# A change to a kernel

A Trainium2 kernel in raw Bass. Each change is traced through the code before it is run; then its result is given, and at the end why.

## The inputs

From the reference program:

~~~python
D_MODEL = 1024
BATCH = 1
SEQ = 256
DEPTH = 2
DEC_BATCH = 1
DEC_SEQ = 256
PAST_LEN = 128
GRID_W = 64
Q_BLOCK = 128
ROPE_THETA = 10000.0
EPS = 1e-6
N_HEADS_A = 8
N_KV_HEADS_A = 2
HEAD_DIM_A = 64
N_HEADS_B = 8
QK_NOPE_DIM = 64
QK_ROPE_DIM = 32
V_DIM_B = 64
Q_LORA = 256
KV_LORA = 128
WIDTH_A = N_HEADS_A * HEAD_DIM_A
WIDTH_B = N_HEADS_B * V_DIM_B
D_MIX = WIDTH_A + WIDTH_B
KV_WIDTH_A = N_KV_HEADS_A * HEAD_DIM_A
D_IN = WIDTH_A + 2 * KV_WIDTH_A + Q_LORA + KV_LORA + QK_ROPE_DIM
D_FF = 2816
CONV_W = 3
N_MOD = 6
kernel_name = "hybrid_gqa_mla_convffn_encoder"
_drawn_inputs = setup_inputs
def setup_inputs(seed: int = 0) -> dict:
    key = jax.random.key(seed)
    ks = jax.random.split(key, 24)
    f32 = jnp.float32
    def nrm(k, shape, scale):
        return jax.random.normal(k, shape, f32) * scale
    def gain(k, shape):
        return 1.0 + 0.02 * jax.random.normal(k, shape, f32)
    return {
        "x_prompt": nrm(ks[0], (BATCH, SEQ, D_MODEL), 1.0),
        "x_sample": nrm(ks[1], (DEC_BATCH, DEC_SEQ, D_MODEL), 1.0),
        "c_prompt": nrm(ks[2], (BATCH, D_MODEL), 1.0),
        "c_sample": nrm(ks[3], (DEC_BATCH, D_MODEL), 1.0),
        "w_ada": nrm(ks[4], (DEPTH, D_MODEL, N_MOD * D_MODEL), 0.02),
        "b_ada": nrm(ks[5], (DEPTH, N_MOD * D_MODEL), 0.01),
        "g_attn": gain(ks[6], (DEPTH, D_MODEL)),
        "w_in": nrm(ks[7], (DEPTH, D_MODEL, D_IN), D_MODEL ** -0.5),
        "g_q_a": gain(ks[8], (DEPTH, HEAD_DIM_A)),
        "g_k_a": gain(ks[9], (DEPTH, HEAD_DIM_A)),
        "g_cq": gain(ks[10], (DEPTH, Q_LORA)),
        "w_uq": nrm(ks[11], (DEPTH, Q_LORA, N_HEADS_B * (QK_NOPE_DIM + QK_ROPE_DIM)), Q_LORA ** -0.5),
        "g_ckv": gain(ks[12], (DEPTH, KV_LORA)),
        "w_ukv": nrm(ks[13], (DEPTH, KV_LORA, N_HEADS_B * (QK_NOPE_DIM + V_DIM_B)), KV_LORA ** -0.5),
        "g_out_a": gain(ks[14], (DEPTH, WIDTH_A)),
        "g_out_b": gain(ks[15], (DEPTH, WIDTH_B)),
        "w_o": nrm(ks[16], (DEPTH, D_MIX, D_MODEL), D_MIX ** -0.5),
        "g_ffn": gain(ks[17], (DEPTH, D_MODEL)),
        "w_up": nrm(ks[18], (DEPTH, D_MODEL, 2 * D_FF), D_MODEL ** -0.5),
        "conv_w": nrm(ks[19], (DEPTH, CONV_W, 2 * D_FF), CONV_W ** -0.5),
        "conv_b": nrm(ks[20], (DEPTH, 2 * D_FF), 0.01),
        "w_down": nrm(ks[21], (DEPTH, D_FF, D_MODEL), D_FF ** -0.5),
        "g_final": gain(ks[22], (D_MODEL,)),
    }
def setup_inputs(seed=0):
    import zlib
    import numpy as np
    out = dict(_drawn_inputs(seed))
    spreads = {}
    factors = {'g_attn': 8.0,
     'g_q_a': 8.0,
     'g_k_a': 8.0,
     'g_cq': 8.0,
     'g_ckv': 6.842,
     'g_out_a': 7.082,
     'g_out_b': 7.209,
     'g_ffn': 5.532,
     'conv_b': 8.0,
     'g_final': 2.821}
    for name, (base, spread) in spreads.items():
        noise = np.random.default_rng([zlib.crc32(name.encode()), seed]).standard_normal(out[name].shape)
        drawn = base * np.exp(spread * noise) if base else spread * noise
        out[name] = __import__('jax').numpy.asarray(drawn.astype(out[name].dtype))
    for name, factor in factors.items():
        out[name] = (out[name] * factor).astype(out[name].dtype)
    return out
~~~

## The kernel

This version passes the check below. Parts that the changes do not touch are left out, as marked.

~~~python
from contextlib import ExitStack
import concourse.bass as bass
import numpy as np
from concourse import mybir
F32 = mybir.dt.float32
F32R = mybir.dt.float32r
ALU = mybir.AluOpType
ACT = mybir.ActivationFunctionType
AX_X = mybir.AxisListType.X
P = 128
D_MODEL = 1024
DEPTH = 2
SEQ = 256
NSEQ = 2
T = NSEQ * SEQ
TT = T // P
KD = D_MODEL // P
# ... lines 18 to 21 left out
HD = 64
KV_HEADS = 2
NOPE = 64
ROT = 32
# ... lines 26 to 29 left out
FT = D_FF // P
N_MOD = 6
# ... lines 32 to 41 left out
SLOT = 1024
RING = 4
GROUPS = [8, 8, 6]
# ... lines 45 to 55 left out
SLOTS = _at
assert sum(GROUPS) == FT
PC_GATTN = 0
PC_GFFN = PC_GATTN + KD
PC_GOUT = PC_GFFN + KD
PC_GCQ = PC_GOUT + KD
PC_GCKV = PC_GCQ + 2
PC_BADA = PC_GCKV + 1
PC_CW = PC_BADA + N_MOD * KD
PC_CB = PC_CW + 3 * 2 * FT
NPC = PC_CB + 2 * FT
SHIFT_A, SCALE_A, GATE_A, SHIFT_F, SCALE_F, GATE_F = range(N_MOD)
PAIRS = [("a", s, (p, p + 4)) for s in range(NSEQ) for p in range(4)]
PAIRS += [("b", s, (h, h + 1)) for s in range(NSEQ) for h in range(0, HEADS, 2)]
NP = len(PAIRS)
NA = NP // 2
def pair_tile(j):
    group, _, heads = PAIRS[j]
# ... lines 74 to 79 left out
QK_BLOCKS = [(0, 0, 8), (1, 8, 2)]
# ... lines 81 to 84 left out
ADA_RING = 4
STREAMED = (2, 3)
N_PE = KD * len(STREAMED)
STREAM_ENDS = [4 * a + 3 for a in range(len(STREAMED))]
DVE_SLOTS = [(n, j) for n in range(len(ORDER)) if n not in STREAMED for j in range(KD)]
K_PE = KD + KD // 2
# ... lines 91 to 121 left out
    at = ADA_SLOT_AT[k - ADA_RING]
# ... lines 123 to 162 left out
    return use
HALF_BANKS = (4, 5, 2)
# ... lines 165 to 171 stand in the diff
        def sem(name):
            return ctx.enter_context(nc.semaphore(name))
        def put(name, shape, dt=F32, at=None):
            size = 4 * int(np.prod(shape[1:]))
            if at is None:
                at = base[0]
                base[0] += (size + 31) // 32 * 32
            return nc.alloc_sbuf_tensor_at(name, shape, dt, offset=at)
# ... lines 180 to 183 left out
        at_act = base[0]
# ... lines 185 to 189 left out
        ada_raw = put("ada_raw", [P, 4, SLOT])
        c_all = put("c_all", [P, NSEQ, SLOT])
        ada_prod = put("ada_prod", [P, SLOT])
        at_proj = base[0]
# ... lines 194 to 196 left out
        rstd = put("rstd", [P, TT])
        root = put("root", [P, TT])
        ssum = put("ssum", [P, T])
        mod = put("mod", [P, DEPTH, N_MOD, KD, NSEQ])
        cact = put("cact", [P, KD, NSEQ])
        par = put("par", [P, DEPTH, NPC])
# ... lines 203 to 205 left out
        ident = put("ident", [P, P])
        ones = put("ones", [P, P])
        eps = put("eps", [P, 1])
# ... lines 209 to 211 left out
        st_lat = put("st_lat", [P, 2, 8])
        st_qk = put("st_qk", [P, 2, 40])
        st_o = put("st_o", [P, 2, 8])
        nmx = put("nmx", [P, NP, 4])
        rsum = put("rsum", [P, NP, 4])
# ... lines 217 to 223 stand in the diff
        qn = put("qn", [P, HEADS // 2, T], at=at_h)
        qr = put("qr", [P, HEADS // 2, T], at=at_h + 8192)
# ... lines 226 to 237 left out
        ka_t = put("ka_t", [P, T], at=at_att + 18432)
        ssq_b = put("ssq_b", [P, T], at=at_att + 18432)
# ... lines 240 to 256 stand in the diff
        def stream_sums(a):
# ... lines 258 to 261 left out
        ps = ctx.enter_context(nc.psum_tensor("ps", [P, 8, 512], F32))
        def qk_stat(r, h0, nh):
            return st_qk[:, r, :].rearrange("p (t h) -> p t h", t=TT)[:, :, h0:h0 + nh]
# ... lines 265 to 275 left out
            return cg_sg[:, L, 1]
# ... lines 277 to 289 stand in the diff
        loaded = sem("loaded")
# ... lines 291 to 297 left out
        ada_landed = [sem(f"ada_landed{j}") for j in range(4)]
        ada_used = sem("ada_used")
        ada_streamed = sem("ada_streamed")
        c_padded = sem("c_padded")
# ... lines 302 to 304 left out
        c_ready = sem("c_ready")
        c_rows_ready = sem("c_rows_ready")
# ... lines 307 to 309 left out
        ssum_ready = sem("ssum_ready")
# ... lines 311 to 317 stand in the diff
        sq_q = sem("sq_q")
        lat_sq = sem("lat_sq")
# ... lines 320 to 324 left out
        qk_root = sem("qk_root")
# ... lines 326 to 363 left out
        def wait_full(eng, L, key, plus=0):
            eng.wait_ge(full[bank(key)], n_use(L, key) + 1 + plus)
        def wait_free(eng, L, key, plus=0):
# ... lines 367 to 382 left out
        def _(sp):
# ... lines 384 to 439 stand in the diff
            for n in range(RING, DEPTH * SLOTS):
# ... lines 441 to 445 left out
            for s, k0, k1 in stores:
                c = slice(s * SEQ, (s + 1) * SEQ)
                sp.wait_ge(y_done, KD * s + k1)
                sp.dma_start(y_t[:, k0:k1, c], x[:, k0:k1, c]).then_inc(stored, 16)
            sp.wait_ge(stored, 16 * len(stores))
        @block.gpsimd
        def _(pool):
            nc.gpsimd.memset(ones[:], 1.0)
            nc.gpsimd.memset(eps[:], EPS)
# ... lines 455 to 461 stand in the diff
                c = slice(q * SLOT // 4, (q + 1) * SLOT // 4)
# ... lines 463 to 522 left out
        def _(pe):
            mm = nc.tensor.matmul
            pe.sem_inc(slot_free, RING - 1)
            def slot(L, s):
                pe.wait_ge(split_done, L * SLOTS + s + 1)
# ... lines 528 to 536 left out
            def norm_sums(n, s):
                pe.wait_ge(ssum_ready, 2 * (n - 1) + s + 1)
                for t in range(2):
                    last = mm(ps[:, 6 + s, SEQ + t:SEQ + t + 1], ssum[:, (2 * s + t) * P:(2 * s + t + 1) * P], ones[:, 0:1],
# ... lines 541 to 547 stand in the diff
                last.then_inc(roots_full, 1)
# ... lines 549 to 607 left out
                    last.then_inc(full[bank(key)], 1)
# ... lines 609 to 626 stand in the diff
                for half in range(2):
# ... lines 628 to 650 stand in the diff
                    return product(out, [r[:, k, t * P:t * P + P] for r in (h_hi, h_lo)], w, first, last, release)
                if L == 0:
                    for k in range(KD):
# ... lines 654 to 666 stand in the diff
                            j = slot(L, S_IN + S_CHUNK[0] + k // 2)
# ... lines 668 to 787 left out
                def prob_transposes(j):
                    if j == 0:
                        for p in (1, 2):
                            pe.wait_ge(free[bank(("key", p))], n_use(L, ("key", p)) + 1)
                    pe.wait_ge(pt_ready, NP * L + j)
                    pe.wait_ge(rows_scaled, NP * L + j + 1)
                    for u in range(2):
                        for q in range(2):
                            for k in range(2):
                                last = nc.tensor.transpose(ps[:, PT_BANK + u, k * SEQ + q * P:k * SEQ + q * P + P],
                                                           prob[:, j % 2, 2 * u + q, k * P:k * P + P], ident[:])
                                if j == 0 and u + q + k == 0:
                                    last.then_inc(slot_free, 1)
                    last.then_inc(pt_full, 1)
# ... lines 802 to 832 left out
                def group_spread(n):
                    pe.wait_ge(group_root, 3 * L + n + 1)
                    for t in GROUP_TILES[n]:
                        at = (t - GROUP_TILES[n][0]) * P
                        last = mm(ps[:, SUM_BANK[n], at:at + P], st_o[:, 0, GROUP_AT[n] + t:GROUP_AT[n] + t + 1].broadcast_to([P, P]),
                                  ident[:], start=True, stop=True)
# ... lines 839 to 845 stand in the diff
                    for r in range(2):
                        k = K_PE + 2 * h + r
                        pe.wait_ge(ada_landed[k % 4], 16 * (k // 4 + 1))
# ... lines 849 to 862 left out
                for i in range(NP + 3):
# ... lines 864 to 875 left out
                        expand_keys(3)
# ... lines 877 to 886 stand in the diff
                        group_sums(0)
# ... lines 888 to 953 left out
        def _(act):
            A = nc.scalar.activation
            prepared = [0]
            def prepare(func):
                n = prepared[0]
                prepared[0] += 1
# ... lines 960 to 967 stand in the diff
                c = slice(s * SEQ, (s + 1) * SEQ)
                if k0 == 0:
                    act.wait_ge(mod_ready, max(ADA_NUMBER[(L, sc)], ADA_NUMBER[(L, sh)]) + 1)
                for k in range(k0, k1):
                    act.wait_ge(xn_ready, 16 * n + 8 * s + k + 1)
                    A(h_hi[:, k, c], xn[:, k % 4, c], ACT.Identity, bias=mod[:, L, sh, k, s:s + 1]).then_inc(h_hi_ready, 1)
            def square(n, e):
# ... lines 975 to 981 left out
                A(sq_x[:, e % 2, c], x[:, m, c], ACT.Square).then_inc(sq_ready, 1)
# ... lines 983 to 1009 left out
            def split_hi(L, s):
                n = L * SLOTS + s
                if n < DEPTH * SLOTS:
                    hi_slot(n % RING, n, 16 * (n // RING + 1))
            def group_roots(L, n):
# ... lines 1015 to 1019 left out
                A(st_o[:, 0, at], st_o[:, 1, at], ACT.Exp, scale=-0.5).then_inc(group_root, 1)
            def output_hi(L, e):
                k, c, hi, _ = event(e)
                act.wait_ge(on_ready, N_EVENTS * L + e + 1)
                nc.scalar.copy(hi, o_t[:, k, c]).then_inc(on_hi_ready, 1)
# ... lines 1025 to 1065 stand in the diff
                    split_hi(L, s)
# ... lines 1067 to 1073 stand in the diff
                      scale=par[:, L, PC_GCQ + i:PC_GCQ + i + 1]).then_inc(ct_hi_ready, 1)
                def take_keys_values(b):
                    wait_full(act, L, ("kv", b))
                    kv2 = ps[:, b, :].rearrange("p (t c) -> p t c", t=2)
                    A(sq_k[:, 2 * b:2 * b + 2, :], kv2[:, :, 0:P], ACT.Square).then_inc(qk_sq, 1)
                    nc.scalar.copy(va[:, 2 * b:2 * b + 2, :, 0:HD],
                                   kv2[:, :, P:2 * P].rearrange("p t (g d) -> p t g d", g=2)).then_inc(va_ready, 1)
                for t in range(TT):
                    wait_full(act, L, ("proj", 0, t))
                    A(sq_qk[:, t, :], ps[:, t, :], ACT.Square).then_inc(qk_sq, 1)
# ... lines 1084 to 1088 left out
                for t in range(TT):
                    wait_full(act, L, ("proj", 1, t))
                    A(junk[:, 0:Q_LORA], ps[:, 4 + t, 0:Q_LORA], ACT.Square, scale=Q_LORA ** -0.5,
                      accum_out=st_lat[:, 0, t:t + 1])
                    nc.scalar.drain()
# ... lines 1094 to 1100 stand in the diff
                    latent_hi(i)
                take_keys_values(1)
                def take_nope(p):
                    key = ("uq", p)
                    wait_full(act, L, key)
                    A(qn[:, p, :], ps[:, bank(key), :], ACT.Identity, scale=QK_B ** -0.5).then_inc(free[bank(key)], 1)
# ... lines 1107 to 1113 stand in the diff
                latent_hi(2)
                split_hi(L, S_WO)
# ... lines 1116 to 1139 left out
                for i in range(NP + 2):
# ... lines 1141 to 1146 left out
                    if i < NP:
                        act.wait_ge(max_ready, NP * L + i + 1)
                        for c in range(4):
                            A(prob[:, i % 2, c, :], ps[:, S_BANK[i % 2] + c // 2, (c % 2) * SEQ:(c % 2 + 1) * SEQ],
                              ACT.Exp, bias=nmx[:, i, c:c + 1], accum_out=rsum[:, i, c:c + 1]).then_inc(exp_ready, 1)
                    if L == 0 and 0 <= i - 1 < 4 * len(STREAMED):
# ... lines 1153 to 1155 left out
                        nc.scalar.copy(part_sb(i - 1), ps[:, QT_BANK, 0:SEQ]).then_inc(part_taken, 1)
# ... lines 1157 to 1163 left out
                for e in range(KD // 2, KD):
                    output_hi(L, e)
# ... lines 1166 to 1172 stand in the diff
                    square(2 * L + 1, e)
                norm(2 * L + 1, L, S_WO + KD)
                split_hi(L, S_UP[0] + 4)
                prepare(ACT.Silu)
                for g, n in enumerate(GROUPS):
                    first = sum(GROUPS[:g])
                    with act.Fori(0, n // 2) as it:
                        for e in range(2):
                            tile = L * FT + first + e
                            for half in range(2):
# ... lines 1183 to 1185 left out
                                A(u_sb[:, e, half, :], ps[:, bank(key), :], ACT.Identity,
                                  bias=par[:, L, bass.ds(ft + PC_CB, 1)],
                                  scale=par[:, L, bass.ds(ft + (PC_CW + 2 * FT), 1)]).then_inc(mid_tap, 1)
                            act.wait_ge(taps_done, 2 * it + (tile + 1))
                            A(sil[:, e, :], u_sb[:, e, 1, :], ACT.Silu).then_inc(sil_ready, 1)
                            act.wait_ge(af_ready, 2 * it + (tile + 1))
                            nc.scalar.copy(a_hi[:, bass.ds(2 * it + e, 1), :], af[:, e:e + 1, :]).then_inc(a_hi_ready, 1)
# ... lines 1193 to 1200 left out
                    else:
                        for e in range(N_UPD - 4):
# ... lines 1203 to 1209 stand in the diff
        def _(dve):
            V = nc.vector
            taken = [KD]
            def landed(n, j):
                dve.wait_ge(ada_landed[j % 4], 16 * (stream(n, j) // 4 + 1))
# ... lines 1215 to 1248 left out
            def ada_half_slot(n, q):
# ... lines 1250 to 1254 left out
                for t in range(2):
                    for s in range(NSEQ):
                        V.scalar_tensor_tensor(out=ada_prod[:, 512 * s:512 * s + 512],
                                               in0=ada_raw[:, q % 4, 512 * t:512 * t + 512], scalar=1.0,
                                               in1=ps[:, 6 + s, :], op0=ALU.mult, op1=ALU.mult,
                                               accum_out=part[:, half, 2 * (q % 4) + t, s:s + 1])
                    V.drain()
                dve.sem_inc(ada_used, 1)
# ... lines 1263 to 1266 left out
            def finish(L, v, total):
                m = mod[:, L, v, :, :]
                bias = par[:, L, PC_BADA + v * KD:PC_BADA + (v + 1) * KD]
                V.tensor_tensor(m, total, bias.rearrange("p (k o) -> p k o", o=1).broadcast_to([P, KD, NSEQ]), ALU.add)
                V.drain()
                if v in (SCALE_A, SCALE_F):
# ... lines 1273 to 1275 left out
                    V.tensor_tensor(m, m, par[:, L, g0:g0 + KD].rearrange("p (k o) -> p k o", o=1).broadcast_to(
# ... lines 1277 to 1285 stand in the diff
                if k == 0:
                    dve.wait_ge(roots_full, 2 * n + s + 1)
                V.scalar_tensor_tensor(out=xn[:, k % 4, c], in0=x[:, k, c],
                                       scalar=mod[:, L, (SCALE_A, SCALE_F)[half], k, s:s + 1],
                                       in1=ps[:, 6 + s, 0:SEQ], op0=ALU.mult, op1=ALU.mult).then_inc(xn_ready, 1)
            def residual(n, s, k):
# ... lines 1292 to 1294 left out
                V.scalar_tensor_tensor(out=h_lo[:, k, c], in0=xn[:, k % 4, c],
                                       scalar=mod[:, L, (SHIFT_A, SHIFT_F)[half], k, s:s + 1],
                                       in1=h_hi[:, k, c].bitcast(F32), op0=ALU.add, op1=ALU.subtract).then_inc(h_ready, 1)
# ... lines 1298 to 1303 left out
            def norm(n, key, half_key, gate, between):
# ... lines 1305 to 1324 left out
                    between(e)
# ... lines 1326 to 1332 stand in the diff
                add_square(n, KD + 1)
                first(2, 3)
# ... lines 1335 to 1341 left out
                dve.sem_inc(ssum_ready, 1)
# ... lines 1343 to 1349 stand in the diff
                    final(1, 0, KD)
            def final(s, k0, k1):
                c = slice(s * SEQ, (s + 1) * SEQ)
                if k0 == 0:
                    dve.wait_ge(roots_full, 4 * DEPTH + s + 1)
                    dve.wait_ge(loaded, 16 * N_LOADS)
                for k in range(k0, k1):
                    V.scalar_tensor_tensor(out=x[:, k, c], in0=x[:, k, c], scalar=gfin[:, k:k + 1], in1=ps[:, 6 + s, 0:SEQ],
                                           op0=ALU.mult, op1=ALU.mult).then_inc(y_done, 1)
            def output_scaled(L, e):
                k, c, _, _ = event(e)
                if e % (KD // 2) == 0:
                    dve.wait_ge(group_full, 3 * L + e // (KD // 2) + 1)
                V.scalar_tensor_tensor(out=o_t[:, k, c], in0=o_t[:, k, c], scalar=par[:, L, PC_GOUT + k:PC_GOUT + k + 1],
                                       in1=sum_view(e // (KD // 2)), op0=ALU.mult, op1=ALU.mult).then_inc(on_ready, 1)
# ... lines 1365 to 1385 left out
            def update_x(L, key, k, v, plus=0, done=True):
                wait_full(dve, L, key, plus)
                for s in range(NSEQ):
                    c = slice(s * SEQ, (s + 1) * SEQ)
                    if type(k) is int:
                        xs, gate = x[:, k, c], mod[:, L, v, k, s:s + 1]
                    else:
                        xs, gate = x[:, bass.ds(k, 1), c], mod[:, L, v, bass.ds(k, 1), s]
                    V.scalar_tensor_tensor(out=xs, in0=ps[:, bank(key), c], scalar=gate, in1=xs,
                                           op0=ALU.mult, op1=ALU.add)
                V.drain()
# ... lines 1397 to 1444 stand in the diff
                    V.scalar_tensor_tensor(out=h_lo[:, k, c], in0=xn[:, k % 4, c], scalar=mod[:, 0, SHIFT_A, k, s:s + 1],
                                           in1=h_hi[:, k, c].bitcast(F32), op0=ALU.add,
# ... lines 1447 to 1449 left out
            for L in range(DEPTH):
# ... lines 1451 to 1463 left out
                def rotate(b):
# ... lines 1465 to 1485 left out
                    for t in range(TT):
# ... lines 1487 to 1495 stand in the diff
                                        st_qk[:, 0, :].rearrange("p (t h o) -> p t h o", t=TT, o=1)[:, t, h0:h0 + nh, :]
                                        .broadcast_to([P, nh, HD]), ALU.mult)
# ... lines 1498 to 1502 left out
                for t in range(TT):
# ... lines 1504 to 1511 stand in the diff
                                    ALU.mult)
# ... lines 1513 to 1525 left out
                four = [r[:].rearrange("p t (o d) -> p t o d", o=1).broadcast_to([P, TT, 4, ROT]) for r in (kr_cos, kr_tmp)]
# ... lines 1527 to 1540 left out
                for p in range(HEADS // 2):
                    key = ("uq", HEADS // 2 + p)
                    wait_full(dve, L, key)
                    V.tensor_tensor(halves(qr[:, p, :]), halves(ps[:, bank(key), :]),
                                    tq[:].rearrange("p (o t) -> p o t", o=1).broadcast_to([P, NSEQ, SEQ]), ALU.mult)
                    V.drain()
# ... lines 1547 to 1554 stand in the diff
                    dve.sem_inc(c_padded, 1)
# ... lines 1556 to 1559 left out
                def take_fill(j):
                    dve.wait_ge(qt_full, NA * L + j + 1)
                    if j >= 2:
                        dve.wait_ge(s_full, NP * L + j - 1)
# ... lines 1564 to 1703 left out
def _pack(inp):
    f = {k: np.asarray(v) for k, v in inp.items()}
    xs = np.concatenate([f["x_prompt"].reshape(SEQ, D_MODEL), f["x_sample"].reshape(SEQ, D_MODEL)], 0)
# ... lines 1707 to 1716 stand in the diff
        for q in range(KD):
# ... lines 1718 to 1723 stand in the diff
    ada = np.stack([ada[n, j] for _, n, j in order])
    slots = np.zeros((DEPTH, SLOTS, P, SLOT), np.float32)
# ... lines 1726 to 1737 left out
        at = S_IN + S_CHUNK[c]
# ... lines 1739 to 1752 left out
    first = 0
# ... lines 1754 to 1760 left out
    par = [_columns(f["g_attn"], KD), _columns(f["g_ffn"], KD),
           _columns(f["g_out_a"][:, mix], KD // 2), _columns(f["g_out_b"], KD // 2),
           _columns(f["g_cq"], 2), _columns(f["g_ckv"], 1), _columns(f["b_ada"], N_MOD * KD),
# ... lines 1764 to 1771 stand in the diff
    return {k: np.ascontiguousarray(v) for k, v in ins.items()}
# ... lines 1773 to 1778 left out
    y = nc.dram_tensor("y_t", (P, KD, T), F32, kind="ExternalOutput").ap()
# ... lines 1780 to 1783 left out
~~~

## The check

Each version is built for the chip and then run in the instruction-level simulator with its race detector on. The run must end, and the outputs must be finite and agree with the reference within bounds. A version can fail by a data race, a semaphore race, a deadlock, NaN or inf, wrong values, a read of memory that it has not written, or a refusal by the build. The simulator fills memory that was never written with NaN and refuses most reads of bytes that still belong to an earlier tile. The race detector takes semaphore waits and drains, with what follows from them, as order. Queue order serves between TensorE's matmuls and transposes, except in the row-tile case below; on another engine it does not order a compute instruction's write after an earlier compute instruction's read, whatever the distance. It also counts as data races, when nothing orders them, two engines on one PSUM bank and 32-partition quadrant, reads included; two matmuls from different row tiles of one tiling mode into one bank and quadrant; and two Pool instructions in which different Q7 cores both read or both write the same 16 partitions, the cores being counted from each operand's start partition. A wait on an engine's compute instruction covers its earlier compute instructions. Most reads of SBUF or PSUM bytes last written under another tensor's name are refused, padding included.

## Change 1, to the kernel above

~~~diff
--- before.py
+++ after.py
@@ -165,7 +165,7 @@
 KEY_BANKS = (7, 4, 5, 7)
 USES = [0] * 8
 USE = [plan_banks(L, USES) for L in range(DEPTH)]
-def encoder_kernel(nc, x_t, x_rows, c_t, c_rows, w_slots, shift_slots, ada_slots, params, g_qk, g_fin, tables, q_table, ident_d, y_t):
+def encoder_kernel(nc, x_t, c_t, c_rows, w_slots, first_slots, ada_slots, params, g_qk, g_fin, tables, q_table, ident_d, y_t):
     ctx = ExitStack()
     with ctx:
         base = [16512]
@@ -217,7 +217,7 @@
         rinv = put("rinv", [P, NP, 4])
         va = put("va", [P, TT, KV_HEADS, HD])
         tq = put("tq", [P, SEQ])
-        scale1 = put("scale1", [P, KD])
+        sel_t = put("sel_t", [P, NSEQ])
         part = put("part", [P, 2, KD, NSEQ])
         unread = put("unread", [P, 6 * DEPTH + 1])
         assert base[0] <= nc.sbuf_usable_end, base[0]
@@ -240,17 +240,18 @@
         kr_pad = put("kr_pad", [P, TT, 4, ROT], at=at_att + 20480)
         kr_cos = put("kr_cos", [P, TT, ROT], at=at_att + 22528)
         o_sq = put("o_sq", [P, 2, SEQ], at=at_att + 22528)
-        shift0 = put("shift0", [P, KD, SLOT], at=at_act)
+        first_raw = put("first_raw", [P, KD, SLOT], at=at_act)
         xn = put("xn", [P, 4, T], at=at_o)
         sq_x = put("sq_x", [P, 2, T], at=at_o + 10240)
         junk = put("junk", [P, 512], at=at_o)
-        x_tok = put("x_tok", [P, TT, D_MODEL], at=at_proj)
+        sq0 = put("sq0", [P, KD, T], at=at_proj)
         c_row = put("c_row", [P, D_MODEL], at=at_h)[0:NSEQ, :]
         sq_qk = put("sq_qk", [P, TT, HEADS * HD], at=at_o)
         rope_tmp = put("rope_tmp", [P, TT, HEADS * HD], at=at_o + 8192)
         sq_k = proj[:, :, C_V:C_V + P]
         c_pad = ada_prod[:, 0:KD * 32].rearrange("p (k c) -> p k c", k=KD)
-        sel = scale1[:, 0:NSEQ]
+        sel = sel_t[:]
+        scale_bias = part[:, 1].rearrange("p k s -> p (k s)")[:, 0:KD]
         def part_sb(h):
             at = KD * 32 + h % 3 * SEQ
             return ada_prod[:, at:at + SEQ]
@@ -277,13 +278,18 @@
         cos_b = tab[:, 0, 2 * HD:].rearrange("p (e d) -> p e d", e=2)
         sin_b = tab[:, 1, 2 * HD:].rearrange("p (e d) -> p e d", e=2)
         c_landed = sem("c_landed")
-        shift0_landed = [sem(f"shift0_landed{k}") for k in range(KD)]
-        shift_full = sem("shift_full")
-        shift_done = sem("shift_done")
+        first_landed = [sem(f"first_landed{k}") for k in range(KD)]
+        columns_full = sem("columns_full")
+        columns_taken = sem("columns_taken")
+        vector_full = sem("vector_full")
+        vector_done = sem("vector_done")
+        scale_bias_ready = sem("scale_bias_ready")
         par_first_landed = sem("par_first_landed")
         par_landed = sem("par_landed")
         x_landed = [sem(f"x_landed{q}") for q in range(KD // 2)]
-        rows_landed = [sem(f"rows_landed{t}") for t in range(TT)]
+        sq0_ready = sem("sq0_ready")
+        sq0_summed = sem("sq0_summed")
+        sums0_full = sem("sums0_full")
         row_ready = sem("row_ready")
         rows_full = sem("rows_full")
         ident_landed = sem("ident_landed")
@@ -311,7 +317,6 @@
         sums_full = sem("sums_full")
         roots_full = sem("roots_full")
         rstd_ready = sem("rstd_ready")
-        root_ready = sem("root_ready")
         xn_ready = sem("xn_ready")
         h_hi_ready = sem("h_hi_ready")
         h_ready = sem("h_ready")
@@ -384,56 +389,44 @@
             def load_ada(n_vec, kt):
                 k = KD * n_vec + kt
                 before = k - ADA_RING
-                if K_PE <= before < K_PE + N_PE:
+                if 0 <= before < KD:
+                    sp.wait_ge(columns_full, before + 1)
+                elif K_PE <= before < K_PE + N_PE:
                     sp.wait_ge(ada_streamed, before - K_PE + 1)
-                else:
-                    sp.wait_ge(ada_used, ADA_RING + before + 1 - (N_PE if before >= K_PE else 0))
+                elif before >= 0:
+                    sp.wait_ge(ada_used, before - KD + 1 - (N_PE if before >= K_PE else 0))
                 sp.dma_start(ada_raw[:, kt % 4, :], ada_slots[k]).then_inc(ada_landed[kt % 4], 16)
             def load_slot(n):
                 j = n % RING
                 sp.wait_ge(raw_free, n + 1)
                 sp.dma_start(w_raw[:, j, :], w_slots[n]).then_inc(raw_landed[j], 16)
-            def load_shift(k):
-                sp.dma_start(shift0[:, k, :], shift_slots[k]).then_inc(shift0_landed[k], 16)
+            def load_first(j):
+                sp.dma_start(first_raw[:, j, :], first_slots[j]).then_inc(first_landed[j], 16)
+                load_ada(0, j)
             def load_x(q):
                 sp.dma_start(x[:, 2 * q:2 * q + 2, :], x_t[:, 2 * q:2 * q + 2, :]).then_inc(x_landed[q], 16)
-            def load_rows(t):
-                sp.dma_start(x_tok[:, t, :], x_rows[:, t, :]).then_inc(rows_landed[t], 16)
             sp.dma_start(cact[:], c_t).then_inc(c_landed, 16)
             sp.dma_start(c_row, c_rows).then_inc(c_landed, 16)
             sp.dma_start(ident[:], ident_d).then_inc(ident_landed, 16)
-            load_ada(0, 0)
             sp.dma_start(par[:, 0, 0:PC_FIRST], params[:, 0, 0:PC_FIRST]).then_inc(par_first_landed, 16)
-            load_shift(0)
-            load_ada(0, 1)
-            load_rows(0)
+            load_x(0)
             load_slot(0)
-            load_rows(1)
-            load_ada(0, 2)
-            load_rows(2)
-            load_rows(3)
-            load_shift(1)
-            load_x(0)
-            load_ada(0, 3)
-            load_shift(2)
+            for q in range(1, KD // 2):
+                load_x(q)
+            load_first(0)
+            load_first(1)
             load_slot(1)
-            load_x(1)
-            load_ada(0, 4)
-            load_shift(3)
+            load_first(2)
+            load_first(3)
             load_slot(2)
-            load_ada(0, 5)
-            load_shift(4)
-            load_x(2)
-            load_ada(0, 6)
-            load_shift(5)
+            load_first(4)
+            load_first(5)
             load_slot(3)
-            load_ada(0, 7)
-            load_shift(6)
+            load_first(6)
+            load_first(7)
             sp.dma_start(gqk[:], g_qk).then_inc(tables_landed, 16)
             sp.dma_start(tab[:], tables).then_inc(tables_landed, 16)
             sp.dma_start(tq[:], q_table).then_inc(q_table_landed, 16)
-            load_x(3)
-            load_shift(7)
             sp.dma_start(par[:, 0, PC_FIRST:], params[:, 0, PC_FIRST:]).then_inc(par_landed, 16)
             sp.dma_start(par[:, 1, :], params[:, 1, :]).then_inc(par_landed, 16)
             sp.dma_start(gfin[:], g_fin).then_inc(loaded, 16)
@@ -455,7 +448,6 @@
             nc.gpsimd.drain()
             pool.sem_inc(const_ready, 1)
             pool.sem_inc(raw_free, RING)
-            pool.wait_ge(c_ready, 1)
             def lo_quarter(j, n, q):
                 if q == 0:
                     pool.wait_ge(hi_done, n + 1)
@@ -541,7 +533,7 @@
                               start=True, stop=True)
                 last.then_inc(sums_full, 1)
             def norm_roots(n, s):
-                pe.wait_ge(rstd_ready, 2 * n + s + 1)
+                pe.wait_ge(rstd_ready, 2 * (n - 1) + s + 1)
                 for t in range(2):
                     last = mm(ps[:, 6 + s, t * P:t * P + P], rstd[:, 2 * s + t:2 * s + t + 1].broadcast_to([P, P]), ident[:],
                               start=True, stop=True)
@@ -609,18 +601,8 @@
             def keep_warm(n, b):
                 for _ in range(n):
                     mm(ps[:, b, P:2 * P], ones[:], ones[:], start=True, stop=True)
-            def keep_warm_by_columns(b):
-                two = ones[:].rearrange("p (o c) -> p o c", o=1).broadcast_to([P, 2, P])
-                four = ones[:].rearrange("p (o c) -> p o c", o=1).broadcast_to([P, 4, P])
-                for _ in range(4):
-                    for u in range(2):
-                        mm(ps[64 * u:64 * u + 64, b, 0:2 * P], ones[:, 0:64], two, start=True, stop=True)
-                for _ in range(2):
-                    for u in range(4):
-                        mm(ps[32 * u:32 * u + 32, b, :], ones[:, 0:32], four, start=True, stop=True)
-                keep_warm(4, b)
             pe.wait_ge(const_ready, 1)
-            keep_warm(8, 5)
+            keep_warm(6, 5)
             pe.wait_ge(ident_landed, 16)
             pe.wait_ge(row_ready, 1)
             for s in range(NSEQ):
@@ -628,23 +610,34 @@
                     last = mm(ps[:, 2 * s + half, :], ident[0:NSEQ, s:s + 1].broadcast_to([NSEQ, P]),
                               c_row[:, 512 * half:512 * half + 512], start=True, stop=True)
                 last.then_inc(rows_full, 1)
-            pe.wait_ge(c_ready, 1)
-            def shift_tile(j):
-                pe.wait_ge(shift0_landed[j], 16)
+            def columns(j):
+                b = 4 + j % 2
+                pe.wait_ge(first_landed[j], 16)
+                pe.wait_ge(ada_landed[j % 4], 16 * (j // 4 + 1))
                 if j >= 2:
-                    pe.wait_ge(shift_done, j - 1)
-                for k in range(KD):
-                    last = mm(ps[:, 4 + j % 2, 0:NSEQ], shift0[:, j, k * P:k * P + P], cact[:, k, :], start=(k == 0),
-                              stop=(k == KD - 1))
-                last.then_inc(shift_full, 1)
+                    pe.wait_ge(vector_done, j - 1)
+                for r in range(2):
+                    raw = first_raw[:, j, :] if r == 0 else ada_raw[:, j % 4, :]
+                    for g in range(4):
+                        last = mm(ps[32 * g:32 * g + 32, b, 0:2 * P], c_pad[:, 4 * r + g, :], raw[:, g * 2 * P:(g + 1) * 2 * P],
+                                  start=r == 0, stop=r == 1)
+                last.then_inc(columns_full, 1)
+            def column_sums(j):
+                b = 4 + j % 2
+                pe.wait_ge(columns_taken, j + 1)
+                for f in range(2):
+                    at = 2 * P + f * NSEQ
+                    last = mm(ps[:, b, at:at + NSEQ], part_sb(j)[:, f * P:f * P + P], sel, start=True, stop=True)
+                last.then_inc(vector_full, 1)
+            pe.wait_ge(c_padded, 1)
+            columns(0)
+            pe.wait_ge(sq0_summed, 1)
+            for s in range(NSEQ):
+                mm(ps[:, 6 + s, 0:SEQ], ones[:], sq0[:, 0, s * SEQ:(s + 1) * SEQ], start=True, stop=True).then_inc(sums0_full, 1)
+            column_sums(0)
+            columns(1)
+            pe.wait_ge(c_rows_ready, NSEQ)
             for L in range(DEPTH):
-                if L == 0:
-                    shift_tile(0)
-                    keep_warm_by_columns(5)
-                    for s in range(NSEQ):
-                        norm_roots(0, s)
-                    shift_tile(1)
-                    pe.wait_ge(c_rows_ready, NSEQ)
                 def part(c, j, k, t, out, first, last, release=0):
                     _, width, n = CHUNKS[c]
                     w = [r[:, j, k % n * width:(k % n + 1) * width] for r in (w_hi, w_lo)]
@@ -654,13 +647,18 @@
                         if k % 2 == 0:
                             j = slot(L, S_IN + S_CHUNK[0] + k // 2)
                         for t in range(TT):
+                            if t == 2:
+                                if k == 0:
+                                    column_sums(1)
+                                if k + 2 < KD:
+                                    columns(k + 2)
                             pe.wait_ge(h_ready, 2 * k + t // 2 + 1)
                             last = part(0, j, k, t, ps[:, t, 0:CHUNKS[0][1]], k == 0, k == KD - 1,
                                         int(t == 0 and k % 2 == 0))
                             if k == KD - 1:
                                 last.then_inc(full[t], 1)
                         if k + 2 < KD:
-                            shift_tile(k + 2)
+                            column_sums(k + 2)
                 for s in range(NSEQ if L > 0 else 0):
                     for k in range(KD):
                         if k % 2 == 0:
@@ -839,7 +837,7 @@
                     last.then_inc(group_full, 1)
                 def stream_products(h):
                     if h == 0:
-                        pe.wait_ge(c_padded, 1)
+                        pe.wait_ge(c_padded, 2)
                     if h + 2 < NA:
                         pe.wait_ge(qt_ready, h + 3)
                     pe.wait_ge(part_taken, h)
@@ -877,10 +875,10 @@
                     if i == NP + 1:
                         out_part(L, 0, (0, 1))
                         group_sums(1)
+                    if 0 <= i - 2 < NP:
+                        prob_transposes(i - 2)
                     if 0 <= i - 3:
                         outputs(i - 3) if i < NP + 2 else None
-                    if 0 <= i - 2 < NP:
-                        prob_transposes(i - 2)
                     if L == 0 and 0 <= i - 1 < 4 * len(STREAMED):
                         stream_products(i - 1)
                     if i == NA + 3:
@@ -960,8 +958,9 @@
                 A(unread[:, n:n + 1], eps[:], func)
             def root_of_norm(n, s):
                 act.wait_ge(sums_full, 2 * (n - 1) + s + 1)
-                A(root[:, 2 * s:2 * s + 2], ps[:, 6 + s, SEQ:SEQ + 2], ACT.Sqrt, bias=eps[:],
-                  scale=1.0 / D_MODEL).then_inc(root_ready, 1)
+                A(root[:, 2 * s:2 * s + 2], ps[:, 6 + s, SEQ:SEQ + 2], ACT.Ln, bias=eps[:], scale=1.0 / D_MODEL)
+                nc.scalar.drain()
+                A(rstd[:, 2 * s:2 * s + 2], root[:, 2 * s:2 * s + 2], ACT.Exp, scale=-0.5).then_inc(rstd_ready, 1)
             def make_h(n, s, k0, k1):
                 L, half = divmod(n, 2)
                 sh, sc = (SHIFT_A, SCALE_A) if half == 0 else (SHIFT_F, SCALE_F)
@@ -1025,41 +1024,51 @@
             act.wait_ge(c_landed, 32)
             A(c_row, c_row, ACT.Silu).then_inc(row_ready, 1)
             A(cact[:], cact[:], ACT.Silu).then_inc(c_ready, 1)
+            nc.scalar.preload_act_table_set("natural_log_exp_and_others")
             act.wait_ge(const_ready, 1)
-            for s in range(NSEQ):
-                act.wait_ge(rows_full, s + 1)
-                nc.scalar.copy(c_all[:, s, :].rearrange("p (b c) -> p b c", b=2), ps[:, 2 * s:2 * s + 2, :]
-                               ).then_inc(c_rows_ready, 1)
-            prepare(ACT.Sqrt)
-            def square_rows(t):
-                act.wait_ge(rows_landed[t], 16)
-                A(x_tok[:, t, :], x_tok[:, t, :], ACT.Square, accum_out=st_o[:, 0, t:t + 1])
-                nc.scalar.drain()
-            def take_shift(j):
-                act.wait_ge(shift_full, j + 1)
-                A(mod[:, 0, SHIFT_A, j, :], ps[:, 4 + j % 2, 0:NSEQ], ACT.Identity,
+            def square_x(q):
+                act.wait_ge(x_landed[q], 16)
+                A(sq0[:, 2 * q:2 * q + 2, :], x[:, 2 * q:2 * q + 2, :], ACT.Square).then_inc(sq0_ready, 1)
+            def take_columns(j):
+                act.wait_ge(columns_full, j + 1)
+                nc.scalar.copy(part_sb(j), ps[:, 4 + j % 2, 0:2 * P]).then_inc(columns_taken, 1)
+            def take_vectors(j):
+                at = 2 * P
+                act.wait_ge(vector_full, j + 1)
+                A(mod[:, 0, SCALE_A, j, :], ps[:, 4 + j % 2, at + NSEQ:at + 2 * NSEQ], ACT.Identity,
+                  bias=scale_bias[:, j:j + 1], scale=par[:, 0, PC_GATTN + j:PC_GATTN + j + 1])
+                A(mod[:, 0, SHIFT_A, j, :], ps[:, 4 + j % 2, at:at + NSEQ], ACT.Identity,
                   bias=par[:, 0, PC_BADA + SHIFT_A * KD + j:PC_BADA + SHIFT_A * KD + j + 1])
                 nc.scalar.drain()
-                act.sem_inc(shift_done, 1)
-            square_rows(0)
-            act.wait_ge(par_first_landed, 16)
-            take_shift(0)
-            split_hi(0, 0)
-            for t in range(1, TT):
-                square_rows(t)
-            A(root[:], st_o[:, 0, 0:TT], ACT.Sqrt, bias=eps[:], scale=1.0 / D_MODEL).then_inc(root_ready, 2)
-            for k in range(KD):
+                act.sem_inc(vector_done, 1)
+            def first_hi(k):
                 for s in range(NSEQ):
                     c = slice(s * SEQ, (s + 1) * SEQ)
                     act.wait_ge(xn_ready, 2 * k + s + 1)
                     A(h_hi[:, k, c], xn[:, k % 4, c], ACT.Identity,
                       bias=mod[:, 0, SHIFT_A, k, s:s + 1]).then_inc(h_hi_ready, 1)
-                if k in (1, 3, 5):
-                    split_hi(0, 1 + k // 2)
-                if k + 1 < KD:
-                    take_shift(k + 1)
-                if k == 6:
-                    split_hi(0, 4)
+            square_x(0)
+            split_hi(0, 0)
+            for q in range(1, KD // 2):
+                square_x(q)
+            take_columns(0)
+            for s in range(NSEQ):
+                sums = ps[:, 6 + s, 0:SEQ]
+                act.wait_ge(sums0_full, s + 1)
+                A(sums, sums, ACT.Ln, bias=eps[:], scale=1.0 / D_MODEL)
+                nc.scalar.drain()
+                A(sums, sums, ACT.Exp, scale=-0.5).then_inc(roots_full, 1)
+            act.wait_ge(scale_bias_ready, 1)
+            take_vectors(0)
+            first_hi(0)
+            take_columns(1)
+            for k in range(KD - 1):
+                take_vectors(k + 1)
+                first_hi(k + 1)
+                if k in (0, 1, 3, 5):
+                    split_hi(0, {0: 1, 1: 2, 3: 3, 5: 4}[k])
+                if k + 2 < KD:
+                    take_columns(k + 2)
             act.wait_ge(par_landed, 32)
             for L in range(DEPTH):
                 for s in range(4 if L > 0 else 5, 7):
@@ -1067,7 +1076,9 @@
                 def root_of_heads(b):
                     _, h0, nh = QK_BLOCKS[b]
                     act.wait_ge(qk_ms, len(QK_BLOCKS) * L + b + 1)
-                    A(qk_stat(1, h0, nh), qk_stat(0, h0, nh), ACT.Sqrt, bias=eps[:], scale=1.0 / HD).then_inc(qk_root, 1)
+                    A(qk_stat(1, h0, nh), qk_stat(0, h0, nh), ACT.Ln, bias=eps[:], scale=1.0 / HD)
+                    nc.scalar.drain()
+                    A(qk_stat(0, h0, nh), qk_stat(1, h0, nh), ACT.Exp, scale=-0.5).then_inc(qk_root, 1)
                 def latent_hi(i):
                     wait_full(act, L, ("lat", i))
                     A(latent(0, i), latent_bank(i), ACT.Identity,
@@ -1094,7 +1105,9 @@
                     A(junk[:, 0:KV_LORA], ps[:, 4 + t, Q_LORA:Q_LORA + KV_LORA], ACT.Square, scale=KV_LORA ** -0.5,
                       accum_out=st_lat[:, 0, 4 + t:5 + t])
                     nc.scalar.drain()
-                A(st_lat[:, 1, :], st_lat[:, 0, :], ACT.Sqrt, bias=eps[:]).then_inc(lat_sq, 1)
+                A(st_lat[:, 1, :], st_lat[:, 0, :], ACT.Ln, bias=eps[:])
+                nc.scalar.drain()
+                A(st_lat[:, 0, :], st_lat[:, 1, :], ACT.Exp, scale=-0.5).then_inc(lat_sq, 1)
                 split_hi(L, 11)
                 take_keys_values(0)
                 for i in range(2):
@@ -1107,7 +1120,6 @@
                 take_nope(0)
                 root_of_heads(1)
                 take_nope(1)
-                nc.scalar.preload_act_table_set("natural_log_exp_and_others")
                 split_hi(L, S_UKV)
                 take_nope(2)
                 take_nope(3)
@@ -1166,7 +1178,6 @@
                 group_roots(L, 2)
                 for e in range(KD, N_EVENTS):
                     output_hi(L, e)
-                prepare(ACT.Sqrt)
                 for e in range(N_UPD - 4):
                     if e < TAIL:
                         split_hi(L, S_WO + 4 + e)
@@ -1203,7 +1214,7 @@
                             if e < TAIL - 1:
                                 split_hi(L, S_DOWN[g] + 5 + e)
                             if e == TAIL:
-                                prepare(ACT.Sqrt)
+                                nc.scalar.preload_act_table_set("natural_log_exp_and_others")
                             square(2 * L + 2, e)
                         norm(2 * L + 2, L, S_DOWN[g] + KD)
         @block.vector
@@ -1277,9 +1288,6 @@
                         [P, KD, NSEQ]), ALU.mult)
                     V.drain()
                 dve.sem_inc(mod_ready, 1)
-            def root_inverse(n, s):
-                dve.wait_ge(root_ready, 2 * n + s + 1)
-                V.reciprocal(rstd[:, 2 * s:2 * s + 2], root[:, 2 * s:2 * s + 2]).then_inc(rstd_ready, 1)
             def scaled(n, s, k):
                 L, half = divmod(n, 2)
                 c = slice(s * SEQ, (s + 1) * SEQ)
@@ -1326,7 +1334,6 @@
                 add_square(n, KD - 1)
                 dve.sem_inc(ssum_ready, 1)
                 update(KD)
-                root_inverse(n, 0)
                 add_square(n, KD)
                 update(KD + 1)
                 first(0, 2)
@@ -1343,7 +1350,6 @@
                 first(6, KD)
                 if n < 2 * DEPTH:
                     residual(n, 0, KD - 1)
-                root_inverse(n, 1)
                 if n < 2 * DEPTH:
                     second_sequence(n)
                 else:
@@ -1397,48 +1403,40 @@
                 dve.sem_inc(free[bank(key)], 1)
                 if done:
                     dve.sem_inc(x_upd, 1)
-            dve.sem_inc(ada_used, 4)
-            def scale_sum(k, s):
-                if s == 0:
-                    dve.wait_ge(ada_landed[k % 4], 16 * (k // 4 + 1))
-                if k == 0:
-                    dve.wait_ge(c_rows_ready, s + 1)
-                V.scalar_tensor_tensor(out=ada_prod[:], in0=ada_raw[:, k % 4, :], scalar=1.0, in1=c_all[:, s, :],
-                                       op0=ALU.mult, op1=ALU.mult, accum_out=part[:, 0, k, s:s + 1])
+            V.memset(c_pad, 0.0)
+            dve.wait_ge(ident_landed, 16)
+            V.tensor_reduce(out=sel, in_=ident[:].rearrange("p (j c) -> p c j", j=4)[:, 0:NSEQ, :], op=ALU.add, axis=AX_X)
+            V.drain()
+            dve.wait_ge(c_ready, 1)
+            V.tensor_copy(c_pad[:, :, 0:NSEQ], cact[:])
+            V.drain()
+            dve.sem_inc(c_padded, 1)
+            dve.wait_ge(par_first_landed, 16)
+            V.tensor_scalar(scale_bias, par[:, 0, PC_BADA + SCALE_A * KD:PC_BADA + (SCALE_A + 1) * KD], 1.0, None, ALU.add)
+            V.drain()
+            V.tensor_tensor(scale_bias, scale_bias, par[:, 0, PC_GATTN:PC_GATTN + KD], ALU.mult)
+            V.drain()
+            dve.sem_inc(scale_bias_ready, 1)
+            for q in range(KD // 2):
+                dve.wait_ge(sq0_ready, q + 1)
+                for k in (2 * q, 2 * q + 1):
+                    if k > 0:
+                        V.tensor_tensor(sq0[:, 0, :], sq0[:, 0, :], sq0[:, k, :], ALU.add)
+                        V.drain()
+            dve.sem_inc(sq0_summed, 1)
+            for s in range(NSEQ):
+                dve.wait_ge(rows_full, s + 1)
+                V.tensor_copy(c_all[:, s, :].rearrange("p (b c) -> p b c", b=2), ps[:, 2 * s:2 * s + 2, :])
                 V.drain()
-                if s == NSEQ - 1:
-                    dve.sem_inc(ada_used, 1)
-            def scale_end(k):
-                V.tensor_scalar(mod[:, 0, SCALE_A, k, :], part[:, 0, k, :], scale1[:, k:k + 1],
-                                par[:, 0, PC_GATTN + k:PC_GATTN + k + 1], ALU.add, ALU.mult)
-                V.drain()
-            scale_sum(0, 0)
-            scale_sum(1, 0)
-            scale_sum(0, 1)
-            scale_sum(1, 1)
-            dve.wait_ge(par_first_landed, 16)
-            V.tensor_scalar(scale1[:], par[:, 0, PC_BADA + SCALE_A * KD:PC_BADA + (SCALE_A + 1) * KD], 1.0, None, ALU.add)
-            V.drain()
-            for k in range(2):
-                scale_end(k)
-            for s in range(NSEQ):
-                scale_sum(2, s)
-            scale_end(2)
-            for s in range(NSEQ):
-                root_inverse(0, s)
-            for s in range(NSEQ):
-                dve.wait_ge(roots_full, s + 1)
+                dve.sem_inc(c_rows_ready, 1)
             for k in range(KD):
-                if k % 2 == 0:
-                    dve.wait_ge(x_landed[k // 2], 16)
+                dve.wait_ge(vector_done, k + 1)
                 for s in range(NSEQ):
                     c = slice(s * SEQ, (s + 1) * SEQ)
+                    if k == 0:
+                        dve.wait_ge(roots_full, s + 1)
                     V.scalar_tensor_tensor(out=xn[:, k % 4, c], in0=x[:, k, c], scalar=mod[:, 0, SCALE_A, k, s:s + 1],
                                            in1=ps[:, 6 + s, 0:SEQ], op0=ALU.mult, op1=ALU.mult).then_inc(xn_ready, 1)
-                if 1 <= k < KD - 2:
-                    for s in range(NSEQ):
-                        scale_sum(k + 2, s)
-                    scale_end(k + 2)
                 for s in range(NSEQ):
                     c = slice(s * SEQ, (s + 1) * SEQ)
                     dve.wait_ge(h_hi_ready, 2 * k + s + 1)
@@ -1487,9 +1485,8 @@
                         V.tensor_tensor(head_tile(b, t), head_tile(b, t), rope_tmp[:, t, 0:nh * HD], ALU.add)
                 def scale_heads(b):
                     w, h0, nh = QK_BLOCKS[b]
+                    V.drain()
                     dve.wait_ge(qk_root, len(QK_BLOCKS) * L + b + 1)
-                    V.reciprocal(qk_stat(0, h0, nh), qk_stat(1, h0, nh))
-                    V.drain()
                     for t in range(TT):
                         V.tensor_tensor(proj[:, t, C_Q + h0 * HD:C_Q + (h0 + nh) * HD].rearrange("p (h d) -> p h d", d=HD),
                                         head_tile(b, t).rearrange("p (h d) -> p h d", d=HD),
@@ -1504,8 +1501,6 @@
                     dve.sem_inc(free[t], 1)
                 ada_at(L, ("in", 1))
                 dve.wait_ge(lat_sq, L + 1)
-                V.reciprocal(st_lat[:, 0, :], st_lat[:, 1, :])
-                V.drain()
                 for t in range(TT):
                     V.tensor_scalar(proj[:, t, C_CQ:C_CKV], ps[:, 4 + t, C_CQ:C_CKV], st_lat[:, 0, t:t + 1], None, ALU.mult)
                     V.tensor_scalar(proj[:, t, C_CKV:C_KR], ps[:, 4 + t, C_CKV:C_KR], st_lat[:, 0, 4 + t:5 + t], None,
@@ -1547,8 +1542,6 @@
                     dve.sem_inc(free[bank(key)], 1)
                 def pad_c():
                     V.memset(c_pad, 0.0)
-                    V.tensor_reduce(out=sel, in_=ident[:].rearrange("p (j c) -> p c j", j=4)[:, 0:NSEQ, :], op=ALU.add,
-                                    axis=AX_X)
                     V.drain()
                     V.tensor_copy(c_pad[:, :, 0:NSEQ], cact[:])
                     V.drain()
@@ -1707,10 +1700,9 @@
     x_t = xs.T.reshape(KD, P, T).transpose(1, 0, 2)
     cs = np.concatenate([f["c_prompt"], f["c_sample"]], 0)
     c_t = cs.reshape(NSEQ, KD, P).transpose(2, 1, 0)
-    x_rows = xs.reshape(TT, P, D_MODEL).transpose(1, 0, 2)
-    first = f["w_ada"][0].reshape(KD, P, N_MOD, KD, P).transpose(2, 3, 1, 0, 4).reshape(N_MOD, KD, P, SLOT)
+    first = f["w_ada"][0].reshape(2, 4, P, N_MOD, KD, P)[:, :, :, [SHIFT_A, SCALE_A]].transpose(0, 4, 2, 1, 3, 5)
+    first_tiles = first.reshape(2, KD, P, SLOT)
     ada = f["w_ada"].reshape(DEPTH, D_MODEL, N_MOD, KD, P).transpose(0, 2, 3, 4, 1)
-    shift = first[SHIFT_A]
     ada = ada[[L for L, _ in ORDER], [v for _, v in ORDER]]
     halved = ada.reshape(-1, KD // 2, 2, P, 2, SLOT // 2).transpose(0, 4, 1, 3, 2, 5).copy()
     for n in HALVED:
@@ -1718,6 +1710,7 @@
             ada[n, q] = halved[n, ada_half(n, q), q % 4].reshape(P, SLOT)
     by_rows = f["w_ada"].reshape(DEPTH, 2, 4, P, N_MOD, 4, SEQ).transpose(0, 4, 5, 1, 3, 2, 6)
     by_rows = by_rows.reshape(DEPTH, N_MOD, KD, P, SLOT)
+    ada[0] = first_tiles[1]
     for n in STREAMED:
         ada[n] = by_rows[ORDER[n]]
     order = sorted(((stream(n, j), n, j) for n in range(len(ORDER)) for j in range(KD)))
@@ -1764,8 +1757,8 @@
            _columns(f["conv_w"], 2 * FT).reshape(P, DEPTH, 6 * FT), _columns(f["conv_b"], 2 * FT)]
     gqk = np.stack([f["g_q_a"], f["g_k_a"]], 1)
     ins = {
-        "x_t": x_t, "x_rows": x_rows, "c_t": c_t, "c_rows": cs, "w_slots": slots.reshape(DEPTH * SLOTS, P, SLOT),
-        "shift_slots": shift, "ada_slots": ada,
+        "x_t": x_t, "c_t": c_t, "c_rows": cs, "w_slots": slots.reshape(DEPTH * SLOTS, P, SLOT),
+        "first_slots": first_tiles[0], "ada_slots": ada,
         "params": np.concatenate(par, -1), "g_qk": np.broadcast_to(gqk, (P, *gqk.shape)),
         "g_fin": _columns(f["g_final"], KD), "tables": _tables(), "q_table": _query_table(), "ident": np.eye(P, dtype=np.float32),
     }
~~~

### Trace

1. Hunks in order.
- Signature: `x_rows` and `shift_slots` go, `first_slots` comes.
- Buffers: `scale1` becomes `sel_t`; `shift0` becomes `first_raw` (32 KiB at `at_act`); `x_tok` becomes `sq0` (16 KiB at `at_proj`); `scale_bias` views `part[:, 1]`.
- Semaphores: 15 removed, 16 added.
- SP: `load_ada` thresholds and initial load order. Pool: the `c_ready` wait goes.
- PE: `norm_roots` threshold; `columns` and `column_sums` on banks 4/5; sums into banks 6/7; `prob_transposes` before `outputs`.
- ACT: Ln/Exp replace Sqrt plus DVE reciprocal; new start-up.
- DVE: new start-up, reciprocals removed, `pad_c` keeps `sel`. Host packing follows.

2. Sizes. `first_raw` is 8*1024*4 = 32768 bytes, as `shift0` was; `sq0` is 8*512*4 = 16384, as `x_tok` was. `sel_t` takes 8 bytes padded to 32, and `scale1` took 32. Nothing grows.

3. Does the packed layout fit the matmuls? `first` has axes (r, g, p, v, j, c), then `transpose(0, 4, 2, 1, 3, 5)` gives (r, j, p, g, v, c), so a slot column is g*256 + v*128 + c. `columns(j)` multiplies `c_pad[:, 4*r+g, :]` by `raw[:, g*2*P:(g+1)*2*P]`, which is model row (4r+g)*128+p. Sequence s of group g lands on partition 32g+s. `sel[p, s]` sums four identity blocks, 1 where p%32 = s, so `column_sums` adds the four groups: shift at columns 256:258, scale at 258:260. `take_vectors` reads exactly those. `scale_bias` is (1+b)*g, hence (sum+1+b)*g. The values agree. `ada[0] = first_tiles[1]` is (8, 128, 1024) and comes after the halving loop.

4. PSUM flags. For r=0 each quadrant of bank b gets `start`; r=1 accumulates in the same columns. The PSUM page of the Trainium skill says `first_mm` clears the bank's bits on written quadrants only, so the four groups are independent. All have K=128, one row tile. `column_sums` clears bits, not data, after `columns_taken`. No partial sum is lost.

5. Bank 4/5 collisions. `columns(2)` waits `vector_done` 1, so `take_vectors(0)` has read bank 4. `column_sums(1)` waits `columns_taken` 2. For j=7, `vector_done` 6 covers `take_vectors(5)`. Closed for first, middle and last. Banks 0-3: DVE drains its `c_all` copy before `c_rows_ready`, and PE waits for `NSEQ` before projecting.

6. Banks 6/7. PE writes the s sum with `sums0_full`; ACT waits s+1, does Ln in place, drains, Exp with `roots_full`; DVE waits s+1. While ACT is on bank 7, DVE is on bank 6. PE increments `roots_full` later for n=1, only after `rstd_ready`, which follows DVE's early waits, so 1 and 2 can come only from ACT. `rstd_ready` now starts at n=1, and `2 * (n - 1) + s + 1` matches one increment per `root_of_norm`.

7. `load_ada` counts. k=4 waits `columns_full` 1; k=11 waits 8; k=12 (before=8) waits `ada_used` 1; k=15 waits 4; before 12 to 27 waits `ada_streamed`; before=28 waits 28-8+1-16 = 5. The initial four and the eight start-up increments are gone, so the count agrees. `ada_landed[0]` reaches 32 only after `columns(0)` waited for 16, so no two loads share it in flight.

8. Can start-up deadlock? SP blocks at `load_first(4)` on `columns_full` 1, which needs `c_padded` and loads already issued. PE k=0 does t=0, 1 with h of k=0, then `column_sums(1)` needs `take_columns(1)`, which follows `first_hi(0)`. `columns(2)` needs `vector_done` 1. `column_sums(2)` needs `take_columns(2)`, after `take_vectors(1)`, `first_hi(1)` and `split_hi(0,1)`, whose slot was loaded before `load_first(2)`. Slot 3 comes after `load_first(5)`, which needs `columns_full` 2; ACT wants it at k=3. At k=5, PE issues `columns(7)` after `vector_done` 6, from ACT k=4. ACT then meets `split_hi(0, 4)` before `take_columns(7)`. Load 4 can be held by `columns_full` 8 at most if ada loads 8 to 11 precede it, and PE has issued `columns(7)` without that split. The interleaving lines are left out; a start-up ada load 12 ahead of slot 4 would have blocked the old `k == 6` split too. The chain runs through.

9. `xn` ring: DVE at k=4 rewrites slot 0, which its own `h_lo` of k=0 read, and the drains of `scale_sum` are gone. Queue order does not help. `vector_done` 5 follows `column_sums(4)`, issued by PE after its h waits through k=2, which cover that read. In general the write at k is behind reads through k-2.

10. `part_sb` ring of three: `take_columns(3)` overwrites what `column_sums(0)` read, and waits `columns_full` 4, a later PE instruction. DVE's removed `x_landed` wait is replaced through `sq0_ready`. `c_row` at `at_h`: ACT no longer waits `rows_full`, but `xn_ready` follows DVE's `rows_full` waits, so `first_hi` is ordered.

11. DVE start-up: the `c_pad` memset and `sel` reduce are drained before the copy; each `sq0[:, 0]` add is drained. `scale_bias` is drained before its increment and par is waited on. Later writes to `part[:, 1]` and `ada_prod` follow `vector_done` 8. `pad_c` raises `c_padded` to 2, the value `stream_products` awaits.

12. Norm statistics. `root_of_heads`: Ln, drain, Exp into `qk_stat(0)`, then `qk_root`; DVE drains its rotation first and reads after the wait. `st_lat` likewise under `lat_sq`. Rewriting `root` for n+1 waits `sums_full`, which follows PE's use of the Exp result. Ln and Exp share one set, per the ScalarE page; Silu is followed by a preload of it at `e == TAIL`.

13. `prob_transposes(i-2)` ahead of `outputs(i-3)`. It waits `pt_ready` NP*L+i-2, so the copy of pair i-3 has left the PT banks. At i=3 it needs `rows_scaled` for pair 1. Does that need `outputs(0)`? The DVE loop and `outputs` are left out, so a cycle cannot be excluded. Nothing printed makes one: `rows_scaled` stems from the exponentials, two iterations earlier. At i=17 transposes of pair 15 precede outputs of pair 14, then i=18 skips outputs as before.

14. No fault found. The riskiest new access is the DVE rewrite of `xn`, closed by `dve.wait_ge(vector_done, k + 1)`; the residual risk is the reordered attention waits. The forecast is that the version passes.

Verdict before the run: it passes the check (chance of passing: 77 in 100).

### Result

The version passed the check.

## Why change 1 passed

A near version failed with a data race:

~~~text
RaceCondition: Single-core race (core 0)
READ(ps) without proper synchronization with prior op WRITE(ps) which is DVE instruction #60, but this READ is only synchronized with DVE instructions through #59.
Prior Instruction I-8624 : DVE TensorTensor out=[dt.float32@ps_set:[[4096, 128], [1, 512]]] in=[dt.float32@ps_set:[[4096, 128], [1, 512]], dt.float32@rope_tmp_112_set:[[2048, 128], [1, 512]]] op=AluOpType.add 
Current Instruction I-8629 : DVE TensorTensor wait:S[qk_root]>=1 out=[dt.float32@proj_60_set+416:[[4736, 128], [1, 512]]] in=[dt.float32@ps_set:[[4096, 128], [1, 512]], dt.float32@st_qk_77_set:[[80, 128], [1, 8], [0, 64]]] op=AluOpType.mult 
~~~

From that version to this one:

~~~diff
--- before.py
+++ after.py
@@ -1486,4 +1486,5 @@
                 def scale_heads(b):
                     w, h0, nh = QK_BLOCKS[b]
+                    V.drain()
                     dve.wait_ge(qk_root, len(QK_BLOCKS) * L + b + 1)
                     for t in range(TT):
~~~

The easiest place to break was `scale_heads`. It multiplies `head_tile(b, t)`, which `rotate` has just written in place with `V.tensor_tensor(head_tile(b, t), head_tile(b, t), rope_tmp[:, t, 0:nh * HD], ALU.add)`. Both run on the Vector engine, whose queue order does not make a read after a write safe: the Vector page of the Trainium skill says so, and the message applies it.

In the passing kernel the `V.reciprocal` of `qk_stat` and the `V.drain()` after it stood between the two. The change moves the inverse root to `root_of_heads` on ACT, so both lines go. The `qk_root` wait does not replace that drain: it is the Vector engine waiting on ACT, and ACT is ordered only behind `qk_ms`.

The near version shows this. Its multiply I-8629, carrying `wait:S[qk_root]>=1`, reads `ps` written by add I-8624, Vector instruction #60, while it is synchronised only through #59. The one differing line is `V.drain()` ahead of that wait. It finishes the rotation's adds before any multiply reads them.

The Vector page also records that one intervening Vector op removed a stale read, and the two named instructions are five ids apart. Whether the near version would harm a chip is therefore unclear (not run).

The trace in hindsight. The forecast was right. Step 12 decided it: "DVE drains its rotation first and reads after the wait". Step 14 ranked the `xn` rewrite as riskiest instead.

Step 6 is false in "While ACT is on bank 7, DVE is on bank 6": DVE first waits `vector_done` 1, which ACT raises in `take_vectors(0)` after both banks' Ln and Exp, so DVE starts only when ACT has left both.

Step 8 rests on the left-out slot-loading loop for slot 4, and step 13 on the left-out DVE loop and `outputs`. The result settles both doubts: no deadlock arose in the simulator.

To carry over. When a change moves a Vector step to another engine and deletes the step with its drain, check what else that drain ordered: a wait on the other engine covers only the Vector instructions whose completion follows from what that engine had waited for, directly or through another engine.
